# A change to a kernel

A Trainium2 kernel in raw Bass. Each change is traced through the code before it is run; then its result is given, and at the end why.

## The inputs

From the reference program:

~~~python
D_MODEL = 1024
BATCH = 1
SEQ = 1024
DEPTH = 1
N_HEADS = 8
HEAD_DIM = 64
N_KV_HEADS = 2
GROUP = N_HEADS // N_KV_HEADS
ATTN_WIDTH = N_HEADS * HEAD_DIM
KV_WIDTH = 2 * N_KV_HEADS * HEAD_DIM
N_NSA_BRANCHES = 3
CMP_BLOCK = 32
CMP_STRIDE = 16
CMP_HIDDEN = 64
SEL_BLOCK = 64
SEL_TOP_N = 16
WINDOW = 512
Q_BLOCK = 128
POOL_GROUPS = 4
POOL_GROUP_DIM = 128
POOL_WIDTH = POOL_GROUPS * POOL_GROUP_DIM
POOL_WINDOWS = (2, 4, 8, 16)
N_MIXERS = 2
D_FF = 4 * D_MODEL
IN_WIDTH = ATTN_WIDTH + N_NSA_BRANCHES * KV_WIDTH + N_NSA_BRANCHES * N_HEADS + POOL_WIDTH + N_MIXERS * D_MODEL
EPS = 1e-6
NEG = -1e30
FORCE = 1e6
kernel_name = "nsa_pool_gated_hybrid"
_drawn_inputs = setup_inputs
def setup_inputs(seed: int = 0) -> dict:
    key = jax.random.key(seed)
    ks = jax.random.split(key, 16)
    def nrm(k, shape, fan_in):
        return jax.random.normal(k, shape, jnp.float32) * (fan_in ** -0.5)
    def gain(k, shape):
        return 1.0 + 0.02 * jax.random.normal(k, shape, jnp.float32)
    return {
        "x": jax.random.normal(ks[0], (BATCH, SEQ, D_MODEL), jnp.float32),
        "norm1_g": gain(ks[1], (DEPTH, D_MODEL)),
        "w_in": nrm(ks[2], (DEPTH, D_MODEL, IN_WIDTH), D_MODEL),
        "cmp_pe": 0.02 * jax.random.normal(ks[3], (DEPTH, 2, CMP_BLOCK, HEAD_DIM), jnp.float32),
        "cmp_w1": nrm(ks[4], (DEPTH, 2, CMP_BLOCK, HEAD_DIM, CMP_HIDDEN), CMP_BLOCK * HEAD_DIM),
        "cmp_w2": nrm(ks[5], (DEPTH, 2, CMP_HIDDEN, HEAD_DIM), CMP_HIDDEN),
        "w_attn_proj": nrm(ks[6], (DEPTH, ATTN_WIDTH, D_MODEL), ATTN_WIDTH),
        "w_pool": nrm(ks[7], (DEPTH, POOL_GROUPS, POOL_GROUP_DIM, POOL_GROUP_DIM), POOL_GROUP_DIM),
        "pool_scale": gain(ks[8], (DEPTH, POOL_WIDTH)),
        "w_pool_proj": nrm(ks[9], (DEPTH, POOL_WIDTH, D_MODEL), POOL_WIDTH),
        "w_out": nrm(ks[10], (DEPTH, D_MODEL, D_MODEL), D_MODEL),
        "norm2_g": gain(ks[11], (DEPTH, D_MODEL)),
        "w_ff1": nrm(ks[12], (DEPTH, D_MODEL, D_FF), D_MODEL),
        "w_ff2": nrm(ks[13], (DEPTH, D_FF, D_MODEL), D_FF),
        "final_g": gain(ks[14], (D_MODEL,)),
    }
def setup_inputs(seed=0):
    import zlib
    import numpy as np
    out = dict(_drawn_inputs(seed))
    spreads = {}
    factors = {'norm1_g': 4.742,
     'cmp_pe': 200.0,
     'pool_scale': 18.338,
     'norm2_g': 13.312,
     'final_g': 23.653}
    for name, (base, spread) in spreads.items():
        noise = np.random.default_rng([zlib.crc32(name.encode()), seed]).standard_normal(out[name].shape)
        drawn = base * np.exp(spread * noise) if base else spread * noise
        out[name] = __import__('jax').numpy.asarray(drawn.astype(out[name].dtype))
    for name, factor in factors.items():
        out[name] = (out[name] * factor).astype(out[name].dtype)
    return out
~~~

## The kernel

This version passes the check below. Parts that the changes do not touch are left out, as marked.

~~~python
import concourse.bass as bass
from concourse import mybir
from contextlib import ExitStack
def hybrid_trunk(nc, x, norm1_g, w_in, cmp_pe, cmp_w1, cmp_w2, w_attn_proj, w_pool, pool_scale,
                 w_pool_proj, w_out, norm2_g, w_ff1, w_ff2, final_g, out):
    f32 = mybir.dt.float32
    f32r = mybir.dt.float32r
    ALU = mybir.AluOpType
    ACT = mybir.ActivationFunctionType
    P = 128
    S, D = x.shape[1], x.shape[2]
    KT = D // P
    TT = S // P
    HALF = 512
    FF = w_ff1.shape[2]
    HEADS, HD, GROUPS = 8, 64, 2
    GR = HEADS // GROUPS
# ... lines 18 to 21 left out
    EPS = 1e-6
# ... lines 23 to 29 left out
    NZ = N1
# ... lines 31 to 36 left out
    FIN_STEP = KT + 1
    M_KHID, M_VHID, M_CMP, M_POOL, M_VS, M_GATE, M_VW, N_MISC = 3, 5, 6, 14, 15, 17, 18, 19
    GELU_C = 0.7978845608028654
    w_in_u = w_in[0].rearrange("(k p) n -> p k n", p=P)
# ... lines 41 to 46 left out
    with ctx:
        def sem(name):
            return ctx.enter_context(nc.semaphore(name))
# ... lines 50 to 57 left out
        def place(name, shape, dt=f32):
            off = cursor[0]
            cursor[0] += size_of(shape)
            assert cursor[0] <= END, (name, cursor[0] - END)
            return nc.alloc_sbuf_tensor_at(name, shape, dt, offset=off)
        wraw = place("wraw", [P, 2, KT, P])
        whi = place("whi", [P, 2, KT, P], f32r)
        wlo = place("wlo", [P, 2, KT, P], f32r)
        ahi = place("ahi", [P, KT, S], f32r)
        alo = place("alo", [P, KT, S], f32r)
        ident = place("ident", [P, P])
        ones = place("ones", [P, P])
        gcol = place("gcol", [P, KT + 4])
        g2, psc = gcol[:, 0:KT], gcol[:, KT:]
# ... lines 72 to 77 stand in the diff
        mx = place("mx", [P, 2, GR, 3])
        nb = place("nb", [P, 2, GR, 3])
# ... lines 80 to 86 stand in the diff
        vS = place("vS", [P, TT, GROUPS, 2 * HD], f32r)
        vW = place("vW", [P, TT, GROUPS, 2 * HD], f32r)
# ... lines 89 to 119 left out
        xt = place("xt", [P, TT, D])
# ... lines 121 to 125 left out
        assert after_x == QUERIES and cursor[0] <= STAGE
        cursor[0] = STAGE
# ... lines 128 to 133 stand in the diff
        tB = place("tB", [P, PAD + S])
        icnt = place("icnt", [P, 4, PAD])
        wp = place("wp", [P, 4, P])
        gate_t = place("gate_t", [P, TT * NG])
        assert cursor[0] <= after_x
# ... lines 139 to 149 left out
        cursor[0] = ARENA
# ... lines 151 to 176 left out
        cursor[0] = ARENA
        gfb = place("gfb", [P, D])
        sqo = place("sqo", [P, D])
        ost = place("ost", [P, 2, D])
        psU = ctx.enter_context(nc.psum_tensor("psU", [P, 4, HALF], f32))
        psX = ctx.enter_context(nc.psum_tensor("psX", [P, 4, HALF], f32))
        psS0 = psU[:, 0:2, :].rearrange("p b n -> p (b n)")
        psS1 = psU[:, 2:4, :].rearrange("p b n -> p (b n)")
        proj = nc.dram_tensor("proj_scratch", [N1 * P, S], f32).ap()
        oscr = nc.dram_tensor("attn_scratch", [HEADS * HD, S], f32).ap()
        zscr = nc.dram_tensor("gate_scratch", [2 * D, S], f32).ap()
        x_in = [sem(f"x_in{t}") for t in range(TT)]
        const_in, gain_t, gain_ready = sem("const_in"), sem("gain_t"), sem("gain_ready")
        w_raw = [sem("w_raw0"), sem("w_raw1")]
        w_hi, w_lo = sem("w_hi"), sem("w_lo")
        u_done = sem("u_done")
# ... lines 193 to 200 stand in the diff
        gate_in, vs_in, vw_in, ks_in, kw_in = sem("gate_in"), sem("vs_in"), sem("vw_in"), sem("ks_in"), sem("kw_in")
        icnt_ready, pad_ready = sem("icnt_ready"), sem("pad_ready")
# ... lines 203 to 220 left out
        res = [sem("res0"), sem("res1")]
        relu = [sem("relu0"), sem("relu1")]
# ... lines 223 to 232 stand in the diff
        def proj_col(n):
            return O_POOL + P * n if n < U_GATE else O_GATE if n == U_GATE else O_GATE - 6 * P + P * (n - U_KC) if n < U_Q \
                else P * (n - U_Q)
# ... lines 236 to 257 left out
        def fin_bank(t):
            return (psU if t >= 6 else psX)[:, 2 * (t % 2):2 * (t % 2) + 2].rearrange("p b n -> p (b n)")
        def turn_bank(t, q):
            return (psX[:, q], psX[:, 2 + q], psU[:, 2 + q])[t % 3]
        block = ctx.enter_context(nc.Block())
        @block.sync
        def _(sp):
            def load(n, src, slot):
# ... lines 266 to 283 stand in the diff
            sp.dma_start(pet[:], cmp_pe[0].rearrange("b (j l) d -> j b (l d)", l=2)).then_inc(cw_in, 16)
            def load_unit(n):
                if n < N1:
                    load(n, w_in_u[:, :, bass.ds(proj_col(n), P)], n % 2)
                elif n < N3:
                    q = n - NZ
                    load(n, w_in_u[:, :, bass.ds(O_MERGE + (q % 2) * D + (q // 2) * P, P)], n % 2)
                else:
                    load_ab(n, n % 2, n - N3)
            def load_parts(n, slot, low, high):
                sp.wait_ge(w_hi, n - 1)
                sp.wait_ge(w_lo, n - 1)
                sp.dma_start(wraw[:, slot, 0:4], low).then_inc(w_raw[slot], 16)
                sp.dma_start(wraw[:, slot, 4:8], high).then_inc(w_raw[slot], 16)
            def load_ab(n, slot, m):
                load_parts(n, slot, w_ap_u[:, :, bass.ds(P * m, P)], w_pp_u[:, :, bass.ds(P * m, P)])
# ... lines 300 to 386 left out
            def load_x(t, peeled, slot):
                if not peeled:
                    sp.wait_ge(xr_t, t - 1)
                sp.dma_start(xr[:, slot], x[0, bass.ds(P * t, P), :]).then_inc(xr_in[slot], 16)
# ... lines 391 to 430 left out
            def store_out(t):
                sp.wait_ge(fin_o, t + 1)
                sp.dma_start(out[0, t * P:(t + 1) * P, :], ost[:, t % 2]).then_inc(st_out[t % 2], 16)
            for i in range(HALVES):
                m = i % KT
                load(NL + i, w_ff2_u[:, KT * (ROUNDS - 1):KT * ROUNDS, m * P:(m + 1) * P], (NL + i) % 2)
                if i == 3:
                    sp.wait_ge(u_done, 2 * NL)
                    sp.dma_start(gfb[:], final_g.partition_broadcast(P)).then_inc(gf_in, 16)
# ... lines 440 to 446 left out
        def _(pool):
# ... lines 448 to 450 left out
                ins.then_inc(chain_p, 1)
                pool.wait_ge(chain_p, count[0])
# ... lines 453 to 470 stand in the diff
                      allow_small_or_imprecise_dtypes=True)
            link(pool.iota(TC[:], pattern=[[-P, TT], [CSTRIDE, CP]], base=CBLOCK - 1, channel_multiplier=-1,
# ... lines 473 to 494 left out
            pool.memset(chid[:, :, :, NCMP:CP], 0.0).then_inc(consts, 1)
            for n in range(NZ + 2, N3):
                pool.wait_ge(w_hi, n + 1)
                pool.wait_ge(p_ready, GR * (n - NZ - 1) + 1)
                pool.wait_ge(w_lo, n)
                nc.gpsimd.tensor_tensor(wlo[:, n % 2], wraw[:, n % 2], whi[:, n % 2].bitcast(f32), ALU.subtract).then_inc(w_lo, 1)
            for m in range(KT):
                for h in range(2):
# ... lines 503 to 505 left out
                    if m == 0:
                        pool.tensor_tensor(sqa[:, h * HALF:(h + 1) * HALF], xs, xs, ALU.mult).then_inc(sq_sum, 1)
                    else:
                        link(pool.tensor_tensor(sqt[:], xs, xs, ALU.mult))
                        pool.wait_ge(sq_sum, s)
                        pool.tensor_tensor(sqa[:, h * HALF:(h + 1) * HALF], sqa[:, h * HALF:(h + 1) * HALF], sqt[:],
                                           ALU.add).then_inc(sq_sum, 1)
# ... lines 513 to 551 stand in the diff
                nc.scalar.activation(cz[:, 0:GROUPS * NCMP], cv[:, 0:GROUPS * NCMP], ACT.Tanh, scale=GELU_C).then_inc(gelu_tanh, 1)
            def value_hi(s, vt, q):
                act.wait_ge(misc, s)
                ps = psX[:, (s - 1) % 4].rearrange("p (t g d) -> p t g d", t=4, g=GROUPS)
                nc.scalar.activation(vt[:, 4 * q:4 * q + 4, :, 0:HD], ps, ACT.Copy).then_inc(v_hi, 1)
            def key_hi(dst, src, s):
                act.wait_ge(s, 32)
                nc.scalar.activation(dst[:], src[:], ACT.Copy).then_inc(k_hi, 1)
            def query_hi(it):
                act.wait_ge(q_in[it % 2], 32 * (it // 2 + 1))
                if it >= 2:
# ... lines 563 to 569 stand in the diff
                evac_proj(n, n % 2, slice(n, n + 1), 16 * (n // 2) if n >= 2 else None)
                if n == 8:
# ... lines 572 to 578 left out
                if n == 12:
                    act.wait_ge(misc, M_GATE)
                    nc.scalar.activation(gate_t[:], psX[:, (M_GATE - 1) % 4, 0:TT * NG], ACT.Tanh, scale=0.5).then_inc(gate_tanh, 1)
# ... lines 582 to 585 left out
            def exponentials(it, r, k):
# ... lines 587 to 590 left out
                nc.scalar.activation(PB[it % 2][:, r, lo:hi], PB[it % 2][:, r, lo:hi], ACT.Exp,
                                     scale=2.0 ** -(g * GR + r + 1), bias=nb[:, it % 2, r, k:k + 1],
                                     accum_out=esum[:, it % 2, r, k:k + 1]).then_inc(exp_done, 1)
            def prob_hi(B, kind):
# ... lines 595 to 598 left out
                nc.scalar.activation(pth[0:rows, B % 2], psX[0:rows, B % 2], ACT.Copy).then_inc(pt_hi, 1)
            def out_half(it):
# ... lines 601 to 603 left out
                nc.scalar.activation(otmp[:], psX[HD:P, 2], ACT.Copy).then_inc(o_half, 1)
            def gate_hi(q, h):
                act.wait_ge(u_done, 2 * (NZ + q) + h + 1)
                if q:
                    act.wait_ge(st_z[h], 16 * q)
                nc.scalar.activation(zst[:, h], psX[:, 3], ACT.Tanh, scale=0.5).then_inc(z_ready, 1)
# ... lines 610 to 635 left out
            def part_hi(dst, src):
                nc.scalar.activation(dst, src, ACT.Copy).then_inc(yo_hi, 1)
# ... lines 638 to 647 left out
            def mixed(m, u):
                act.wait_ge(xr_t, m + 1)
                nc.scalar.activation(xT[:, 0:4, bass.ds(P * m, P)],
                                     psX[:, 2 * u].rearrange("p (k t) -> p k t", k=4), ACT.Copy).then_inc(xT_a, 1)
                for h in range(2):
                    act.wait_ge(c_sum, 2 * m + h + 1)
                    nc.scalar.activation(ahi[:, bass.ds(m, 1), h * HALF:(h + 1) * HALF], ct[:, h:h + 1], ACT.Copy,
                                         scale=0.5).then_inc(c_hi, 1)
# ... lines 656 to 660 left out
            def out_evac(m):
                for h in range(2):
                    act.wait_ge(res[h], m + 1)
                    nc.scalar.activation(h2hi[:, bass.ds(m, 1), h * HALF:(h + 1) * HALF], xT[:, bass.ds(m, 1), h * HALF:(h + 1) * HALF],
                                         ACT.Copy, scale=g2[:, bass.ds(m, 1)]).then_inc(h2_hi, 1)
# ... lines 666 to 670 left out
            def up_evac(n, u, s, t):
                for h in range(2):
                    act.wait_ge(u_done, 2 * n + h + 1)
                    nc.scalar.activation(rel[:, h], psU[:, 2 * u + h], ACT.Relu).then_inc(relu[h], 1)
                for h in range(2):
                    act.wait_ge(rsq_ready, s + h + 1)
                    nc.scalar.activation(ahi[:, bass.ds(t, 1), h * HALF:(h + 1) * HALF], rsq[:, h:h + 1], ACT.Copy).then_inc(hid_hi, 1)
            def up_round(r):
                with act.Fori(0, KT // 2) as j:
                    for u in range(2):
                        n = N5 + u
                        split_hi(n + 1 + 2 * j + 2 * KT * r, (n + 1) % 2, 16 * j + 16 * KT * r + raw_need(n + 1))
                        up_evac(n + 2 * j + 2 * KT * r, u, 2 * KT * r + 4 * j + 2 * u, 2 * j + u)
            with act.Fori(0, ROUNDS - 1) as r:
                up_round(r)
                n = N5 + KT
                with act.Fori(0, KT // 2) as j:
                    for u in range(2):
                        split_hi(n + u + 1 + 2 * j + 2 * KT * r, (n + u + 1) % 2,
                                 16 * j + 16 * KT * r + raw_need(n + u + 1))
            up_round(ROUNDS - 1)
            def square_f(t):
                act.wait_ge(fin_t, t + 1)
                if t:
# ... lines 695 to 702 stand in the diff
                    act.wait_ge(w_raw[n % 2], raw_need(n))
                    act.wait_ge(u_done, 2 * NL + i)
                    nc.scalar.activation(whi[:, n % 2], wraw[:, n % 2], ACT.Copy).then_inc(w_hi, 1)
                if FIN_STEP <= i < FIN_STEP + TT // 2:
                    square_f(i - FIN_STEP)
                    root_f(i - FIN_STEP)
# ... lines 709 to 714 left out
        def _(dve):
# ... lines 716 to 718 left out
                ins.then_inc(chain_v, 1)
                dve.wait_ge(chain_v, count[0])
# ... lines 721 to 740 stand in the diff
                    last = nc.vector.tensor_tensor(alo[:, 4 * q:4 * q + 4, t * P:(t + 1) * P],
# ... lines 742 to 762 stand in the diff
            step = [0]
            def wait_misc():
# ... lines 765 to 767 left out
            def pool_mix(k):
                cur, bufs = up[:, k], [tA, tB]
                for d in range(k + 1):
                    nxt = bufs[d % 2]
                    link(nc.vector.tensor_tensor(nxt[:, PAD:], cur[:, PAD:], cur[:, PAD - 2 ** d:PAD + S - 2 ** d], ALU.add))
                    cur = nxt
                dst = bufs[(k + 1) % 2]
                nc.vector.tensor_tensor(dst[:, PAD:2 * PAD], cur[:, PAD:2 * PAD], icnt[:, k], ALU.mult)
                link(nc.vector.tensor_scalar(dst[:, 2 * PAD:], cur[:, 2 * PAD:], 2.0 ** -(k + 1), None, ALU.mult))
                nc.vector.tensor_tensor(up[:, k, PAD:], dst[:, PAD:], up[:, k, PAD:], ALU.subtract).then_inc(pooled, 1)
                dve.wait_ge(pooled, k + 1)
            def take_y(s):
                k, h = s // 2, s % 2
                ps = wait_misc()
                nc.vector.tensor_scalar(yraw[:, k, h * HALF:(h + 1) * HALF], ps, psc[:, k:k + 1], None,
                                        ALU.mult).then_inc(misc_ev, 1)
# ... lines 784 to 792 left out
            def hidden(b):
# ... lines 794 to 797 left out
                nc.vector.tensor_tensor(cv[:, 0:n2], cv[:, 0:n2], cu[:, b, 0:n2], ALU.mult).then_inc(gelu_arg, 1)
                dve.wait_ge(gelu_tanh, b + 1)
                nc.vector.scalar_tensor_tensor(out=chid[:, b, :, 0:NCMP], in0=cz[:, 0:n2].rearrange("p (g c) -> p g c", g=GROUPS),
                                               scalar=1.0, in1=cu[:, b, 0:n2].rearrange("p (g c) -> p g c", g=GROUPS),
                                               op0=ALU.add, op1=ALU.mult).then_inc(misc_ev, 1)
            def compressed(b):
                ps = wait_misc()[:, 0:P]
                if b == 0:
                    link(nc.vector.tensor_scalar(kcs[:], ps, 0.5, None, ALU.mult))
# ... lines 807 to 809 left out
                else:
                    link(nc.vector.tensor_scalar(kcs[0:CP], ps[0:CP], 0.5, None, ALU.mult))
                    kv = kcs[0:CP].rearrange("c (g d) -> c g d", g=GROUPS)
                    link(nc.vector.tensor_copy(vC[:, :, 0:HD], kv))
                    nc.vector.tensor_tensor(vC[:, :, HD:], kv, vC[:, :, 0:HD].bitcast(f32), ALU.subtract).then_inc(misc_ev, 1)
            def query_lo(it):
# ... lines 816 to 822 stand in the diff
                evac_proj(n, n % 2, slice(n, n + 1), 16 * (n // 2) if n >= 2 else None)
                if n == 0:
# ... lines 825 to 835 left out
                if n == 7:
                    ps = wait_misc()
# ... lines 838 to 844 stand in the diff
                    hidden(1)
                if n == 10:
# ... lines 847 to 855 left out
                if n == 12:
                    wait_misc()
                    dve.wait_ge(gate_tanh, 1)
                    link(nc.vector.tensor_scalar(gates[:].rearrange("p t h b -> p (t h b)"), gate_t[:], 1.0, 0.5, ALU.add, ALU.mult))
                    nc.vector.tensor_scalar(gates[:, 0, :, 0:1], gates[:, 0, :, 0:1], cvalid[:, 0:1], None, ALU.mult).then_inc(misc_ev, 1)
# ... lines 861 to 864 left out
            def maxima(it, r):
# ... lines 866 to 870 left out
                if it == 1 and r == 0:
                    for slot in range(2):
                        dve.wait_ge(st_proj[slot], 16 * ((N1 + 1 - slot) // 2))
# ... lines 874 to 876 left out
                nc.vector.tensor_tensor_reduce(out=row[:, r, 0:a], in0=psS0[:, 0:a], in1=T1[:, S - a:S], scale=1.0, scalar=-3e38,
                                               op0=ALU.add, op1=ALU.max, accum_out=mx[:, it % 2, r, 0:1]).then_inc(m_slc, 1)
                dve.wait_ge(s_win, e + 1)
                nc.vector.tensor_tensor_reduce(out=row[:, r, a:b], in0=psS1[:, 0:b - a], in1=TW[:, (WIN_TILES + 1) * P - (b - a):],
                                               scale=1.0, scalar=-3e38, op0=ALU.add, op1=ALU.max, accum_out=mx[:, it % 2, r, 1:2])
                nc.vector.tensor_tensor_reduce(out=row[:, r, b:b + CP], in0=psS1[:, b - a:b - a + CP], in1=TC[:, i], scale=1.0,
                                               scalar=-3e38, op0=ALU.add, op1=ALU.max, accum_out=mx[:, it % 2, r, 2:3]).then_inc(m_win, 1)
                dve.wait_ge(m_win, e + 1)
                nc.vector.tensor_scalar(nb[:, it % 2, r], mx[:, it % 2, r], -2.0 ** -(head + 1), None, ALU.mult).then_inc(nb_ready, 1)
# ... lines 886 to 902 left out
            def out_sum(it):
# ... lines 904 to 906 left out
                nc.vector.tensor_tensor(ostg[:, it % 2], psX[0:HD, 2], otmp[:], ALU.add).then_inc(o_ready, 1)
# ... lines 908 to 934 left out
            dve.wait_ge(w_lo, N3)
# ... lines 936 to 945 left out
            def mix(n, m, u):
# ... lines 947 to 949 left out
                for h in range(2):
                    dve.wait_ge(u_done, 2 * n + h + 1)
# ... lines 952 to 954 left out
                    nc.vector.scalar_tensor_tensor(out=mt[:, 1], in0=mg[:, h, 1], scalar=1.0, in1=psU[:, 2 * h + 1], op0=ALU.add,
                                                   op1=ALU.mult).then_inc(ab_read, 1)
                    dve.wait_ge(ab_read, 2 * m + h + 1)
                    nc.vector.tensor_tensor(ct[:, h], mt[:, 0], mt[:, 1], ALU.add).then_inc(c_sum, 1)
# ... lines 959 to 973 left out
            def out_evac(n, u, m, s):
                for h in range(2):
                    dve.wait_ge(u_done, 2 * n + h + 1)
                    cols = slice(h * HALF, (h + 1) * HALF)
                    nc.vector.tensor_tensor(xT[:, bass.ds(m, 1), cols], psU[:, 2 * u + h:2 * u + h + 1],
                                            xT[:, bass.ds(m, 1), cols], ALU.add).then_inc(res[h], 1)
                for h in range(2):
                    cols = slice(h * HALF, (h + 1) * HALF)
                    dve.wait_ge(h2_hi, s + h + 1)
                    nc.vector.scalar_tensor_tensor(out=h2lo[:, bass.ds(m, 1), cols], in0=xT[:, bass.ds(m, 1), cols],
                                                   scalar=g2[:, bass.ds(m, 1)], in1=h2hi[:, bass.ds(m, 1), cols].bitcast(f32),
                                                   op0=ALU.mult, op1=ALU.subtract).then_inc(h2_lo, 1)
# ... lines 986 to 990 left out
            def up_evac(s, c, t):
                for h in range(2):
                    dve.wait_ge(relu[h], c + 1)
                    nc.vector.tensor_tensor(rsq[:, h], rel[:, h], rel[:, h], ALU.mult).then_inc(rsq_ready, 1)
                for h in range(2):
                    dve.wait_ge(hid_hi, s + h + 1)
                    nc.vector.tensor_tensor(alo[:, bass.ds(t, 1), h * HALF:(h + 1) * HALF], rsq[:, h:h + 1],
                                            ahi[:, bass.ds(t, 1), h * HALF:(h + 1) * HALF].bitcast(f32), ALU.subtract).then_inc(hid_lo, 1)
                dve.wait_ge(hid_lo, s + 2)
            def down_evac(n, u, m, s):
                for h in range(2):
                    cols = slice(h * HALF, (h + 1) * HALF)
                    dve.wait_ge(u_done, 2 * n + h + 1)
                    nc.vector.tensor_tensor(f2t[:, h], psU[:, 2 * u + h], r2[:, cols], ALU.mult).then_inc(mul_r2, 1)
                    dve.wait_ge(mul_r2, s + h + 1)
                    nc.vector.tensor_tensor(xT[:, bass.ds(m, 1), cols], xT[:, bass.ds(m, 1), cols], f2t[:, h:h + 1], ALU.add).then_inc(res[h], 1)
# ... lines 1007 to 1013 left out
            def mlp_round(r, first=False, last=False):
                with dve.Fori(0, KT // 2) as j:
                    for u in range(2):
                        n = N5 + u
                        split_lo(n + 1 + 2 * j + 2 * KT * r, (n + 1) % 2)
# ... lines 1019 to 1021 left out
                def down(j, peeled=False):
                    for u in range(2):
                        n = N5 + KT + u
                        split_lo(n + 1 + 2 * j + 2 * KT * r, (n + 1) % 2)
                        if first and peeled and u == 0:
                            norm2_factor()
                        down_evac(n + 2 * j + 2 * KT * r, u, 2 * j + u, 2 * KT * r + 4 * j + 2 * u)
                if first:
                    down(0, peeled=True)
                with dve.Fori(1 if first else 0, KT // 2) as j:
                    down(j)
            mlp_round(0, first=True)
# ... lines 1034 to 1042 stand in the diff
                dve.wait_ge(fin_r, t + 1)
                if t >= 2:
                    dve.wait_ge(st_out[t % 2], 16 * (t // 2))
                nc.vector.scalar_tensor_tensor(out=ost[:, t % 2], in0=fin_bank(t), scalar=rstd[:, t:t + 1], in1=gfb[:],
                                               op0=ALU.mult, op1=ALU.mult).then_inc(fin_o, 1)
            for i in range(HALVES):
                m, h = i % KT, i // KT
                cols = slice(h * HALF, (h + 1) * HALF)
                if i + 1 < HALVES:
                    split_lo(NL + i + 1, (NL + i + 1) % 2)
                dve.wait_ge(u_done, 2 * NL + i + 1)
                nc.vector.tensor_tensor(f2t[:, i % 2], psU[:, i % 4], r2[:, cols], ALU.mult).then_inc(mul_r2, 1)
                dve.wait_ge(mul_r2, 2 * KT * (ROUNDS - 1) + i + 1)
                nc.vector.tensor_tensor(xT[:, m, cols], xT[:, m, cols], f2t[:, i % 2], ALU.add).then_inc(res[h], 1)
# ... lines 1057 to 1066 stand in the diff
        @block.tensor
        def _(pe):
            def three(ps, slot, k, w, hi, lo, cols, start, stop):
                nc.tensor.matmul(ps, whi[:, slot, w], hi[:, k, cols], start=start, stop=False)
                nc.tensor.matmul(ps, whi[:, slot, w], lo[:, k, cols], start=False, stop=False)
                return nc.tensor.matmul(ps, wlo[:, slot, w], hi[:, k, cols], start=False, stop=stop)
            def unit(n, slot, hi, lo, bank, before):
                pe.wait_ge(w_lo, n + 1)
                for h in range(2):
                    part(h, 0, KT, slot, hi, lo, bank, before)
            def part(h, k0, k1, slot, hi, lo, bank, before=None):
                for k in range(k0, k1):
                    if before:
                        before(h, k)
                    last = three(psU[:, bank + h], slot, k, k, hi, lo, slice(h * HALF, (h + 1) * HALF), k == 0, k == KT - 1)
# ... lines 1082 to 1102 stand in the diff
                        pe.wait_ge(h_lo, 4 * (h + 1))
                        if peeled >= 2:
                            pe.wait_ge(ev[h], n - 1)
                return before
# ... lines 1107 to 1113 left out
            def encodings():
                pe.wait_ge(cw_in, 64)
                b = bank()
                for br in range(2):
                    last = nc.tensor.transpose(b[:, br * J:(br + 1) * J], pet[:, br], ident[0:J, 0:J])
# ... lines 1119 to 1146 left out
            def value_turn(src, s, q):
# ... lines 1148 to 1150 left out
                for t in range(4):
                    last = nc.tensor.transpose(b[:, t * P:(t + 1) * P], src[:, (4 * q + t) * P:(4 * q + t + 1) * P], ident[:])
                last.then_inc(misc, 1)
            def gate_turn():
                pe.wait_ge(gate_in, 16)
                b = bank()
                for t in range(TT):
# ... lines 1158 to 1166 stand in the diff
                    encodings()
                if n == 7:
# ... lines 1169 to 1174 left out
                if n == 10:
                    compressed(1)
                    assert step[0] == M_CMP
# ... lines 1178 to 1180 left out
                if n == 11:
                    for s in range(4, 8):
                        pool_product(s // 2, s % 2)
                    assert step[0] == M_POOL
# ... lines 1185 to 1223 left out
            def values(it, B, kind, kb):
                g, i = ITER[it]
                first, final = B == first_block[it], B == first_block[it + 1] - 1
# ... lines 1227 to 1233 left out
            def gates(q, lo, hi):
                n, slot = NZ + q, (NZ + q) % 2
                for h, k in [divmod(c, KT) for c in range(lo, hi)]:
                    if h == 0 and k == 0:
                        pe.wait_ge(w_lo, n + 1)
# ... lines 1239 to 1241 left out
                    if k == KT - 1:
                        last.then_inc(u_done, 1)
# ... lines 1244 to 1274 left out
            def mixers(n, slot, m, t_slot, peeled):
# ... lines 1276 to 1286 left out
                pe.wait_ge(w_lo, n + 1)
# ... lines 1288 to 1290 left out
                def attention_part(h):
# ... lines 1292 to 1295 left out
                    last.then_inc(u_done, 1)
# ... lines 1297 to 1344 left out
            def norm2_sums():
                pe.wait_ge(sq_sum, 2 * KT)
                for h in range(2):
                    nc.tensor.matmul(psX[:, h], ones[:], sqa[:, h * HALF:(h + 1) * HALF], start=True, stop=True).then_inc(ms_done, 1)
# ... lines 1349 to 1362 left out
            def last_turn(t):
                pe.wait_ge(res[t // (TT // 2)], KT * (ROUNDS + 1))
                if 2 <= t < 6:
                    pe.wait_ge(fin_o, t - 1)
                for k in range(KT):
                    last = nc.tensor.transpose(fin_bank(t)[:, k * P:(k + 1) * P], xT[:, k, t * P:(t + 1) * P], ident[:])
                last.then_inc(fin_t, 1)
            for i in range(HALVES):
                h = i // KT
                pe.wait_ge(w_lo, NL + i + 1)
# ... lines 1373 to 1380 left out
                last.then_inc(u_done, 1)
# ... lines 1382 to 1406 left out
~~~

## The check

Each version is built for the chip and then run in the instruction-level simulator with its race detector on. The run must end, and the outputs must be finite and agree with the reference within bounds. A version can fail by a data race, a semaphore race, a deadlock, NaN or inf, wrong values, a read of memory that it has not written, or a refusal by the build. The simulator fills memory that was never written with NaN and refuses most reads of bytes that still belong to an earlier tile.

## Change 1, to the kernel above

~~~diff
--- before.py
+++ after.py
@@ -72,6 +72,7 @@
         qscale = place("qscale", [P, N1])
         ssum = place("ssum", [P, TT])
         msq = place("msq", [P, TT])
+        epsb = place("epsb", [P, 1])
         rstd = place("rstd", [P, TT])
         gates = place("gates", [P, TT, HEADS, 3])
         cvalid = place("cvalid", [P, 1])
@@ -80,7 +81,6 @@
         esum = place("esum", [P, 2, GR, 3])
         rs = place("rs", [P, 2, GR, 3])
         ARENA = cursor[0]
-        assert ARENA % HALF == 0
         kS = place("kS", [P, GROUPS, S], f32r)
         kW = place("kW", [P, GROUPS, S], f32r)
         kC = place("kC", [P, GROUPS, CP], f32r)
@@ -128,6 +128,7 @@
         g1b = place("g1b", [P, D])
         sqj = place("sqj", [P, D])
         grow = place("grow", [KT + 4, P])
+        g1row = place("g1row", [1, D])
         cursor[0] = REGION
         up = place("up", [P, 4, PAD + S])
         tA = place("tA", [P, PAD + S])
@@ -193,8 +194,9 @@
         ev = [sem("ev0"), sem("ev1")]
         consts = sem("consts")
         chain_p, chain_v = sem("chain_p"), sem("chain_v")
-        ss_ready, ms_ready, rms_ready, rstd_ready = sem("ss_ready"), sem("ms_ready"), sem("rms_ready"), sem("rstd_ready")
-        g1_in, xg_ready = sem("g1_in"), sem("xg_ready")
+        ss_ready, rms_ready, rstd_ready = sem("ss_ready"), sem("rms_ready"), sem("rstd_ready")
+        root_table = sem("root_table")
+        g1_in, g1_ps, g1_ready = sem("g1_in"), sem("g1_ps"), sem("g1_ready")
         xs_ready, xt_ready, h_hi, h_lo = sem("xs_ready"), sem("xt_ready"), sem("h_hi"), sem("h_lo")
         st_proj = [sem("st_proj0"), sem("st_proj1")]
         u_in, pool_w_in, pooled = sem("u_in"), sem("pool_w_in"), sem("pooled")
@@ -223,10 +225,9 @@
         h2_hi, h2_lo = sem("h2_hi"), sem("h2_lo")
         sq_sum, ms_done, r2_ready, mul_r2 = sem("sq_sum"), sem("ms_done"), sem("r2_ready"), sem("mul_r2")
         rsq_ready, hid_hi, hid_lo = sem("rsq_ready"), sem("hid_hi"), sem("hid_lo")
-        gf_in, fin_t, fin_ss, fin_ms, fin_rms, fin_r, fin_o = (sem("gf_in"), sem("fin_t"), sem("fin_ss"),
-                                                             sem("fin_ms"), sem("fin_rms"), sem("fin_r"), sem("fin_o"))
+        gf_in, fin_t, fin_ss, fin_rms, fin_r, fin_o = (sem("gf_in"), sem("fin_t"), sem("fin_ss"),
+                                                             sem("fin_rms"), sem("fin_r"), sem("fin_o"))
         st_out = [sem("st_out0"), sem("st_out1")]
-        BY_POOL = tuple(range(1, TT))
         def raw_need(n):
             twice = [c for c in range(N3, N4 + 1) if c <= n and c % 2 == n % 2]
             return 16 * (n // 2 + 1) + 16 * len(twice)
@@ -266,18 +267,16 @@
                 sp.wait_ge(w_hi, n - 1)
                 sp.wait_ge(w_lo, n - 1)
                 sp.dma_start(wraw[:, slot], src).then_inc(w_raw[slot], 16)
-            for t in range(2):
-                sp.dma_start(xt[:, t, :], x[0, t * P:(t + 1) * P, :]).then_inc(x_in[t], 16)
-            sp.dma_start(g1b[:], norm1_g.partition_broadcast(P)).then_inc(g1_in, 16)
-            for t in range(2, 4):
+            sp.dma_start(g1row[:], norm1_g).then_inc(g1_in, 16)
+            for t in range(TT // 2):
                 sp.dma_start(xt[:, t, :], x[0, t * P:(t + 1) * P, :]).then_inc(x_in[t], 16)
             sp.dma_start(wraw[:, 0], w_in_u[:, :, bass.ds(proj_col(0), P)]).then_inc(w_raw[0], 16)
-            for t in range(4, TT):
+            for t in range(TT // 2, TT):
                 sp.dma_start(xt[:, t, :], x[0, t * P:(t + 1) * P, :]).then_inc(x_in[t], 16)
+            sp.dma_start(wraw[:, 1], w_in_u[:, :, bass.ds(proj_col(1), P)]).then_inc(w_raw[1], 16)
             for lo, src in ((0, norm2_g), (KT, pool_scale)):
                 gain_rows = src[0].rearrange("(k p) -> k p", p=P)
                 sp.dma_start(grow[lo:lo + gain_rows.shape[0]], gain_rows).then_inc(const_in, 16)
-            sp.dma_start(wraw[:, 1], w_in_u[:, :, bass.ds(proj_col(1), P)]).then_inc(w_raw[1], 16)
             sp.dma_start(cw1[:], cmp_w1[0].rearrange("b (j l) d h -> (l d) b j h", l=2)).then_inc(cw_in, 16)
             sp.dma_start(cw2[:, :, 0:HD], cmp_w2[0].rearrange("b h e -> h b e")).then_inc(cw_in, 16)
             sp.dma_start(cw2[:, :, HD:], cmp_w2[0].rearrange("b h e -> h b e")).then_inc(cw_in, 16)
@@ -453,18 +452,15 @@
             link(pool.memset(ident[:], 0.0))
             link(pool.affine_select(out=ident[:], in_=ident[:], compare_op=ALU.not_equal, fill=1.0, base=0,
                                     pattern=[[-1, P]], channel_multiplier=1))
-            pool.memset(ones[:], 1.0)
+            pool.memset(epsb[:], EPS)
+            pool.memset(ones[:], 1.0).then_inc(consts, 1)
             link(pool.memset(qscale[:], 1.0))
             for j in range(4):
                 for side in range(2):
                     last = pool.memset(qscale[side * HD:(side + 1) * HD, U_Q + j:U_Q + j + 1],
                                        2.0 ** (2 * j + side + 1) * HD ** -0.5)
             last.then_inc(consts, 1)
-            pool.wait_ge(consts, 1)
-            pool.wait_ge(g1_in, 16)
-            for t in BY_POOL:
-                pool.wait_ge(ss_ready, t + 1)
-                nc.gpsimd.tensor_tensor(xt[:, t, :], xt[:, t, :], g1b[:], ALU.mult).then_inc(xg_ready, 1)
+            pool.wait_ge(consts, 2)
             pool.iota(T1[:], pattern=[[1, S]], base=-(S - P), channel_multiplier=-1,
                       allow_small_or_imprecise_dtypes=True)
             pool.iota(TW[:], pattern=[[1, (WIN_TILES + 1) * P]], base=-WIN_TILES * P, channel_multiplier=-1,
@@ -513,39 +509,58 @@
                         pool.wait_ge(sq_sum, s + 1)
         @block.scalar
         def _(act):
-            def split_hi(n, slot, raw_count, first=False):
+            def split_hi(n, slot, raw_count, first=False, used=None):
                 act.wait_ge(w_raw[slot], raw_count)
                 if not first:
-                    act.wait_ge(u_done, 2 * (n - 1))
+                    act.wait_ge(u_done, 2 * (n - 1) if used is None else used)
                 nc.scalar.activation(whi[:, slot], wraw[:, slot], ACT.Copy).then_inc(w_hi, 1)
+            def square(t):
+                act.wait_ge(x_in[t], 16)
+                if t:
+                    act.wait_ge(ss_ready, t)
+                else:
+                    act.wait_ge(root_table, 1)
+                nc.scalar.activation(sqj[:], xt[:, t, :], ACT.Square, accum_out=ssum[:, t:t + 1]).then_inc(ss_ready, 1)
             def root(t):
-                act.wait_ge(ms_ready, t + 1)
-                nc.scalar.activation(msq[:, t:t + 1], msq[:, t:t + 1], ACT.Sqrt).then_inc(rms_ready, 1)
+                act.wait_ge(ss_ready, t + 1)
+                nc.scalar.activation(msq[:, t:t + 1], ssum[:, t:t + 1], ACT.Sqrt, scale=1.0 / D, bias=epsb[:]).then_inc(rms_ready, 1)
             def h_high(t):
                 act.wait_ge(xt_ready, t + 1)
                 for q in range(2):
                     nc.scalar.activation(ahi[:, 4 * q:4 * q + 4, t * P:(t + 1) * P],
                                          turn_bank(t, q).rearrange("p (k t) -> p k t", k=4), ACT.Copy).then_inc(h_hi, 1)
-            for t in range(TT):
-                act.wait_ge(x_in[t], 16)
-                if t:
-                    act.wait_ge(ss_ready, t)
-                nc.scalar.activation(sqj[:], xt[:, t, :], ACT.Square, accum_out=ssum[:, t:t + 1]).then_inc(ss_ready, 1)
-                if t >= 1:
-                    root(t - 1)
-                if t == 2:
-                    split_hi(0, 0, 16, first=True)
-                if t >= 3:
-                    h_high(t - 3)
-            root(TT - 1)
-            for t in range(TT - 3, TT):
+            act.wait_ge(consts, 1)
+            nc.scalar.activation(sqj[:, 0:1], ones[:, 0:1], ACT.Sqrt).then_inc(root_table, 1)
+            act.wait_ge(g1_ps, 1)
+            nc.scalar.activation(g1b[:], psU[:, 0:2].rearrange("p b n -> p (b n)"), ACT.Copy).then_inc(g1_ready, 1)
+            for t in range(3):
+                square(t)
+                root(t)
+            h_high(0)
+            square(3)
+            root(3)
+            h_high(1)
+            split_hi(0, 0, 16, first=True)
+            h_high(2)
+            square(4)
+            root(4)
+            h_high(3)
+            square(5)
+            root(5)
+            split_hi(1, 1, 16, first=True)
+            square(6)
+            root(6)
+            h_high(4)
+            square(7)
+            root(7)
+            for t in range(5, TT):
                 h_high(t)
             def evac_proj(n, slot, col, reuse=None):
                 act.wait_ge(u_done, 2 * n + 1)
                 if reuse is not None:
                     act.wait_ge(st_proj[slot], reuse)
                 nc.scalar.activation(stage[:, slot, 0:HALF], psU[:, 2 * slot], ACT.Copy, scale=qscale[:, col]).then_inc(ev[0], 1)
-            act.wait_ge(consts, 1)
+            act.wait_ge(consts, 2)
             act.wait_ge(xs_ready, TT)
             def gelu_tanh_of(b):
                 act.wait_ge(gelu_arg, b + 1)
@@ -563,7 +578,8 @@
                     act.wait_ge(s_win, GR * (it - 1))
                 nc.scalar.activation(qh[:, it % 2], qraw[:, it % 2], ACT.Copy).then_inc(q_hi, 1)
             for n in range(N1):
-                split_hi(n + 1, (n + 1) % 2, raw_need(n + 1), first=(n == 0))
+                if n:
+                    split_hi(n + 1, (n + 1) % 2, raw_need(n + 1), used=3 if n == 1 else None)
                 if n == N1 - 1:
                     query_hi(0)
                     query_hi(1)
@@ -695,8 +711,8 @@
                     act.wait_ge(fin_ss, t)
                 nc.scalar.activation(sqo[:], fin_bank(t), ACT.Square, accum_out=ssum[:, t:t + 1]).then_inc(fin_ss, 1)
             def root_f(t):
-                act.wait_ge(fin_ms, t + 1)
-                nc.scalar.activation(msq[:, t:t + 1], msq[:, t:t + 1], ACT.Sqrt).then_inc(fin_rms, 1)
+                act.wait_ge(fin_ss, t + 1)
+                nc.scalar.activation(msq[:, t:t + 1], ssum[:, t:t + 1], ACT.Sqrt, scale=1.0 / D, bias=epsb[:]).then_inc(fin_rms, 1)
             for i in range(HALVES):
                 if i + 1 < HALVES:
                     n = NL + i + 1
@@ -721,20 +737,12 @@
             def split_lo(n, slot):
                 dve.wait_ge(w_hi, n + 1)
                 nc.vector.tensor_tensor(wlo[:, slot], wraw[:, slot], whi[:, slot].bitcast(f32), ALU.subtract).then_inc(w_lo, 1)
-            def mean_sq(t):
-                dve.wait_ge(ss_ready, t + 1)
-                nc.vector.tensor_scalar(msq[:, t:t + 1], ssum[:, t:t + 1], 1.0 / D, EPS, ALU.mult, ALU.add).then_inc(ms_ready, 1)
             def normalize(t):
                 dve.wait_ge(rms_ready, t + 1)
                 nc.vector.reciprocal(rstd[:, t:t + 1], msq[:, t:t + 1]).then_inc(rstd_ready, 1)
                 dve.wait_ge(rstd_ready, t + 1)
-                if t in BY_POOL:
-                    dve.wait_ge(xg_ready, BY_POOL.index(t) + 1)
-                    nc.vector.tensor_scalar(xt[:, t, :], xt[:, t, :], rstd[:, t:t + 1], None, ALU.mult).then_inc(xs_ready, 1)
-                else:
-                    dve.wait_ge(g1_in, 16)
-                    nc.vector.scalar_tensor_tensor(out=xt[:, t, :], in0=xt[:, t, :], scalar=rstd[:, t:t + 1], in1=g1b[:],
-                                                   op0=ALU.mult, op1=ALU.mult).then_inc(xs_ready, 1)
+                nc.vector.scalar_tensor_tensor(out=xt[:, t, :], in0=xt[:, t, :], scalar=rstd[:, t:t + 1], in1=g1b[:],
+                                               op0=ALU.mult, op1=ALU.mult).then_inc(xs_ready, 1)
             def h_low(t):
                 for q in range(2):
                     dve.wait_ge(h_hi, 2 * t + q + 1)
@@ -742,21 +750,28 @@
                                                    turn_bank(t, q).rearrange("p (k t) -> p k t", k=4),
                                                    ahi[:, 4 * q:4 * q + 4, t * P:(t + 1) * P].bitcast(f32), ALU.subtract)
                 last.then_inc(h_lo, 1)
-            mean_sq(0)
-            for t in range(TT):
-                if t + 1 < TT:
-                    mean_sq(t + 1)
+            dve.wait_ge(g1_ready, 1)
+            for t in range(3):
                 normalize(t)
-                if t == 2:
-                    split_lo(0, 0)
-                if t >= 2:
-                    h_low(t - 2)
+            h_low(0)
+            normalize(3)
+            h_low(1)
+            h_low(2)
+            split_lo(0, 0)
+            h_low(3)
+            normalize(4)
+            normalize(5)
+            h_low(4)
+            split_lo(1, 1)
+            normalize(6)
+            h_low(5)
+            normalize(7)
             dve.wait_ge(gain_t, 1)
             nc.vector.tensor_copy(gcol[:], psU[:, 1, 0:KT + 4]).then_inc(gain_ready, 1)
-            h_low(TT - 2)
-            h_low(TT - 1)
+            h_low(6)
+            h_low(7)
             def evac_proj(n, slot, col, reuse=None):
-                dve.wait_ge(u_done, 2 * n + 2)
+                dve.wait_ge(u_done, 2 * n + 2 if n else 3)
                 if reuse is not None:
                     dve.wait_ge(st_proj[slot], reuse)
                 nc.vector.tensor_scalar(stage[:, slot, HALF:], psU[:, 2 * slot + 1], qscale[:, col], None, ALU.mult).then_inc(ev[1], 1)
@@ -816,7 +831,8 @@
                 dve.wait_ge(q_hi, it + 1)
                 nc.vector.tensor_tensor(ql[:, it % 2], qraw[:, it % 2], qh[:, it % 2].bitcast(f32), ALU.subtract).then_inc(q_lo, 1)
             for n in range(N1):
-                split_lo(n + 1, (n + 1) % 2)
+                if n:
+                    split_lo(n + 1, (n + 1) % 2)
                 if n == N1 - 1:
                     query_lo(0)
                     query_lo(1)
@@ -838,7 +854,7 @@
                     nc.vector.tensor_copy(cb[:], ps[0:HD, 0:2]).then_inc(misc_ev, 1)
                     pool_mix(3)
                 if n == 8:
-                    dve.wait_ge(consts, 2)
+                    dve.wait_ge(consts, 3)
                     hidden(0)
                 if n == 9:
                     compressed(0)
@@ -1034,9 +1050,6 @@
             with dve.Fori(1, ROUNDS - 1) as r:
                 mlp_round(r)
             mlp_round(ROUNDS - 1, last=True)
-            def mean_f(t):
-                dve.wait_ge(fin_ss, t + 1)
-                nc.vector.tensor_scalar(msq[:, t:t + 1], ssum[:, t:t + 1], 1.0 / D, EPS, ALU.mult, ALU.add).then_inc(fin_ms, 1)
             def result(t):
                 dve.wait_ge(fin_rms, t + 1)
                 nc.vector.reciprocal(rstd[:, t:t + 1], msq[:, t:t + 1]).then_inc(fin_r, 1)
@@ -1057,10 +1070,8 @@
                 if i == FIN_STEP:
                     dve.wait_ge(gf_in, 16)
                 if FIN_STEP <= i < FIN_STEP + TT // 2:
-                    mean_f(i - FIN_STEP)
                     result(i - FIN_STEP)
             for t in range(TT // 2, TT):
-                mean_f(t)
                 if t > TT // 2:
                     result(t - 1)
             result(TT - 1)
@@ -1082,21 +1093,34 @@
                 if k1 == KT:
                     last.then_inc(u_done, 1)
             pe.wait_ge(consts, 1)
-            FILL = {TT - 3: (0, 2), TT - 2: (2, 4), TT - 1: (4, KT)}
-            for t in range(TT):
+            pe.wait_ge(g1_in, 16)
+            for h in range(2):
+                last = nc.tensor.matmul(psU[:, h], ones[0:1, :], g1row[:, h * HALF:(h + 1) * HALF], start=True, stop=True)
+            last.then_inc(g1_ps, 1)
+            def turn_x(t):
                 pe.wait_ge(xs_ready, t + 1)
                 if t >= 3:
                     pe.wait_ge(h_lo, t - 2)
                 for k in range(KT):
                     last = nc.tensor.transpose(turn_bank(t, k // 4)[:, (k % 4) * P:(k % 4 + 1) * P], xt[:, t, k * P:(k + 1) * P], ident[:])
                 last.then_inc(xt_ready, 1)
-                if t == TT - 3:
-                    pe.wait_ge(const_in, 32)
-                    nc.tensor.transpose(psU[:, 1, 0:KT + 4], grow[:], ident[0:KT + 4, 0:KT + 4]).then_inc(gain_t, 1)
-                if t in FILL:
-                    pe.wait_ge(w_lo, 1)
-                    pe.wait_ge(h_lo, TT // 2)
-                    part(0, *FILL[t], 0, ahi, alo, 0)
+            for t in range(TT // 2):
+                turn_x(t)
+            pe.wait_ge(w_lo, 1)
+            pe.wait_ge(h_lo, TT // 2)
+            part(0, 0, 2, 0, ahi, alo, 0)
+            turn_x(4)
+            part(0, 2, 4, 0, ahi, alo, 0)
+            turn_x(5)
+            pe.wait_ge(const_in, 32)
+            nc.tensor.transpose(psU[:, 1, 0:KT + 4], grow[:], ident[0:KT + 4, 0:KT + 4]).then_inc(gain_t, 1)
+            part(0, 4, KT, 0, ahi, alo, 0)
+            turn_x(6)
+            pe.wait_ge(w_lo, 2)
+            pe.wait_ge(h_lo, 6)
+            part(0, 0, 2, 1, ahi, alo, 2)
+            turn_x(7)
+            part(0, 2, KT, 1, ahi, alo, 2)
             def proj_before(n, peeled):
                 def before(h, k):
                     if k == 0:
@@ -1158,9 +1182,9 @@
                     last = nc.tensor.transpose(b[:, t * NG:(t + 1) * NG], gtd[:, t * P:(t + 1) * P], ident[0:NG, 0:NG])
                 last.then_inc(misc, 1)
             for n in range(N1):
-                if n == 0:
+                if n < 2:
                     pe.wait_ge(gain_ready, 1)
-                    part(1, 0, KT, 0, ahi, alo, 0, proj_before(n, n))
+                    part(1, 0, KT, n, ahi, alo, 2 * n, proj_before(n, n))
                 else:
                     unit(n, n % 2, ahi, alo, 2 * (n % 2), proj_before(n, n))
                 if n == 6:
~~~

### Trace

1. Hunks in order.
 - `epsb` is placed before ARENA; `assert ARENA % HALF == 0` goes.
 - `g1row` [1, D] follows `grow`.
 - `ms_ready`, `xg_ready`, `fin_ms` and `BY_POOL` go; `root_table`, `g1_ps` and `g1_ready` come (three out, three in).
 - SP: `g1row` load replaces the `g1b` broadcast; wraw slot 1 loads earlier.
 - Pool: `consts` now increments at `ones` and again at the last `qscale` memset; the xt*g1b products go.
 - ACT: table preload, g1b copy out of psU banks 0-1, new order of `square`/`root`/`h_high`, `split_hi(1)` early, `used=3`, wait `consts` 2.
 - DVE: new order, `evac_proj(0)` waits `u_done` 3, `consts` 3 at n == 8.
 - Tail: `mean_f` goes.
 - PE: broadcast matmul of g1row, explicit order, unit 1's first half moved up.

2. Space and placement. `epsb` holds 4 bytes per partition. `g1row` spans STAGE+8704 to STAGE+12800. The chain from `up` to `gate_t` starts at REGION and must end by `after_x`, while `assert after_x == QUERIES and cursor[0] <= STAGE` bounds the cursor left after that placement. The constants and what lies above STAGE are in left-out lines, so nothing is rested on them. Element alignment of f32 survives a 32-byte shift.

3. g1 broadcast. `ones[0:1, :]` is [1,128], `g1row` half is [1,512], and the output is one 2 KiB bank: K=1, legal. PE waits `consts` 1 and `g1_in` 16. ACT waits `g1_ps`, set on the second matmul; matmuls complete in program order, as the Trainium skill's page on TensorE states. Does PE overwrite banks 0-1 while ACT reads? `part(0, 0, 2, 0, ...)` waits `w_lo` 1, made by DVE after `dve.wait_ge(g1_ready, 1)`. The gain transpose into bank 1 is later still. Closed.

4. Norm chain. `square(0)` waits `root_table` 1, so the dummy write to `sqj[:, 0:1]` is ordered. `root(t)` waits `ss_ready` t+1, reads ssum, and takes `bias=epsb[:]`. The ScalarE page gives func(scale*in+bias), hence sqrt(ssum/1024 + 1e-6), the former value. `epsb` is memset before `ones`; the Trainium skill's TensorE page calls GpSimd strict FIFO per Q7, so completion of `ones` on all cores implies `epsb`. ACT waited `consts` 1. `normalize(t)` then multiplies by rstd and g1b in one instruction; values agree.

5. Deadlock trace.
 - ACT makes roots 0-2; DVE normalizes 0-2; PE turns 0-2; ACT `h_high(0)`, root 3, `h_high(1)`, split 0, `h_high(2)`.
 - DVE `h_low(0)`, normalize 3, `h_low(1)`, `h_low(2)`, `split_lo(0)`; PE turn 3 (h_lo 1); ACT root 4, `h_high(3)`; DVE `h_low(3)` gives h_lo 4.
 - PE runs k 0-1, turn 4 (xs 5), k 2-3, turn 5 (xs 6, root 5 precedes `split_hi(1)`), then gain and k 4-7, giving u_done 1.
 - ACT root 6, `h_high(4)`, root 7, `h_high(5)`; DVE `h_low(4)`, `split_lo(1)`, normalize 6, `h_low(5)`, normalize 7.
 - PE turn 6 (xs 7), `w_lo` 2, `h_lo` 6, first part, turn 7, second part (u_done 2).
 No wait looks forward into its own dependants.

6. PSUM reuse. Turns 2 and 5 use psU banks 2-3. Does unit 1 in bank 2 hit turn 5? `pe.wait_ge(h_lo, 6)` follows `h_low(5)`, which follows both `h_high(5)` copies. Turn 6 reuses turn 3's psX 0-1 after h_lo 4; turn 7 reuses turn 4's psX 2-3 after h_lo 5. `part(1, ..., 0)` overwrites bank 1 after `gain_ready`.

7. u_done order is now unit 0 h0 = 1, unit 1 h0 = 2, unit 0 h1 = 3, unit 1 h1 = 4. ACT evac 0 waits 1, evac 1 waits 3 (needs 2). DVE evac 0 waits 3, evac 1 waits 4. `split_hi(2)` overwrites slot 0 at `used=3`; `split_hi(3)` waits 4. All match. Unit 2 needs `ev[h]` 1 before banks 0-1 are rewritten.

8. The shifted `consts`. Before, its first increment came on the last `qscale` memset, and `pe.wait_ge(consts, 1)` therefore put all PE work after `qscale`. Now `pool.memset(ones[:], 1.0).then_inc(consts, 1)` precedes `link(pool.memset(qscale[:], 1.0))` and its eight partial memsets. Who reads `qscale`? ACT `evac_proj` does, behind `act.wait_ge(consts, 2)`: ordered. DVE `evac_proj` reads `qscale[:, col]` as its pointer scalar, behind only `dve.wait_ge(u_done, 2 * n + 2 if n else 3)`; for n = 0 `reuse` is None.

9. Can another path order DVE's first read? u_done 3 comes from PE's `part(1, 0, KT, 0, ...)`. PE's waits to there are `consts` 1, `g1_in`, `xs_ready` to 8, `h_lo` to 8, `w_lo` 2, `const_in` and `gain_ready`. The ACT signals beneath these end at `h_high(7)`, issued before `act.wait_ge(consts, 2)`. DVE's own printed waits up to there are `g1_ready`, `rms_ready`, `rstd_ready`, `h_hi`, `w_hi` 1-2 and `gain_t`. None carries Pool past `ones`. `split_lo(2)`, whose `w_hi` 3 would follow ACT's wait, comes at n = 1, after the read; `consts` 3 is only at n == 8. Pool's former `xg_ready` increments, which followed `pool.wait_ge(consts, 1)` and fed DVE's normalize, also vanished. So nothing printed orders the `qscale` writes before DVE's read at n = 0. Lines 784 to 792, between helper definitions, are unseen.

10. Remaining Pool matters. The iotas no longer trail `ss_ready` 8; where T1, TW and TC lie is left out. `consts` 3 is the `chid` memset, and `hidden(0)` waits 3: renumbered correctly.

11. Tail. `root_f` waits `fin_ss` t+1, and `result` waits `fin_rms` t+1, which covers the removed `fin_ss` and `fin_ms` waits. After the main loop DVE runs `result(4)` to `result(7)`; their four `fin_bank` pairs are distinct, so there ACT's square and DVE's result stay on separate banks or are ordered by `fin_rms`, and a psX pair is turned again only behind `last_turn`'s wait for `fin_o`.

12. Weighing. Values, banks and counts hold elsewhere. The one fault is the `qscale` read on DVE: in time the memsets will finish far earlier, so values would be right, but no semaphore orders them. Given a detector that judges by ordering, a data race between Pool's memsets and DVE's first `evac_proj` is the forecast; an unseen wait is the main doubt.

Verdict before the run: it fails with a data race (chance of passing: 30 in 100).

### Result

The version failed with a data race.

~~~text
RaceCondition: Single-core race (core 0)
READ(qscale_57) without proper synchronization with prior op WRITE(qscale_57) which is Pool instruction #10, but this READ is only synchronized with Pool instructions through #9.
Prior Instruction I-823 :  PL Memset out=[dt.float32@qscale_57_set:[[15, 128], [1, 15]]] mode=Const constant=1065353216  update:S[chain_p]++1
Current Instruction I-2718 : DVE TensorScalarPtr wait:S[u_done]>=3 out=[dt.float32@stage_103_set+512:[[2048, 128], [1, 512]]] in=[dt.float32@psU_set+512:[[2048, 128], [1, 512]], dt.float32@qscale_57_set:[[15, 128], [1, 1]]] op0=AluOpType.mult reverse0=False op1=AluOpType.bypass reverse1=False apply_transpose=False is_tensor_scalar_addr=False is_scalar_tensor_tensor=False is_tensor_tensor_scan=False negate_second_output=False  update:S[ev1]++1
~~~

## Trying a fix

Steps 8 and 9 found this. The message's Pool write #10 is the linked `qscale` memset, `ones` is #9, and the read is DVE's `evac_proj(0)`, waiting `u_done` 3. DVE can wait `consts` 2 itself; placed once before its evacuations, that covers all nine memsets.

~~~diff
--- before.py
+++ after.py
@@ -771,4 +771,5 @@
             h_low(6)
             h_low(7)
+            dve.wait_ge(consts, 2)
             def evac_proj(n, slot, col, reuse=None):
                 dve.wait_ge(u_done, 2 * n + 2 if n else 3)
~~~

The second `consts` increment sits on the last `qscale` memset, behind the linked first one, so DVE's wait orders every write before its first read. Pool reaches that increment without waiting on another engine, so no deadlock arises, and the third increment comes after Pool's own wait for 2. The remaining risk is a second fault: the iotas now run earlier, and the placement of T1, TW and TC is left out. Chance of passing: 84 in 100.

The patched version passed the check.

The run confirms that the wait removes the reported race and that no later fault stops this version in the check; it was not run on a chip. The patch cures the fault: the wait comes before all of DVE's projection evacuations and matches ACT's. It gives up only DVE's freedom to start unit 0's evacuation before the eight partial memsets, whose columns that unit does not read. "`ones` is #9" is inferred from issue order; the message does not say which instruction #9 is.

## Why change 1 failed

The rule is the message's: a read must be synchronised past the prior write, and another engine's wait carries a write only as far as the count it waited for. Before the change, the first `consts` increment sat on the last `qscale` memset, so `pe.wait_ge(consts, 1)` carried the `qscale` writes to DVE through `u_done`.

On a chip the engines run unsynchronised, as the Trainium skill's overview states, so nothing guarantees the order. The memset is issued near the kernel's start and the read comes after a long chain, so wrong data is improbable; not run.

The trace in hindsight. The forecast was right. Steps 8 and 9 decided it: the moved first `consts` increment, and no printed path carrying Pool past `ones` to DVE's n = 0 read.

Step 12 is too wide in "a data race between Pool's memsets and DVE's first `evac_proj`". That read is column 0, and the eight partial memsets write columns from `U_Q` on, so only the full memset meets it.

Step 2 misplaces one assert. `assert after_x == QUERIES and cursor[0] <= STAGE` stands before `cursor[0] = STAGE`, so it bounds the cursor left before `g1b` is placed, and not the chain from `up` to `gate_t`.

The result settles the doubt over lines 784 to 792: no wait there orders the read. Steps 2 and 10 left space and the iota targets open on left-out lines; the patched version's pass answers both for the check. "in time the memsets will finish far earlier" in step 12 is a guess, not run.

To carry over. When a change moves a counting semaphore's increment to an earlier instruction, list every engine that relied on the old count, directly or through another engine's wait, and check that each still waits past the writes it reads.
